# A change to a kernel

A Trainium2 kernel in Tile. Each change is traced through the code before it is run; then its result is given, and at the end why.

## The inputs

From the reference program:

~~~python
D_MODEL = 1024
BATCH = 1
SEQ = 256
DEPTH = 2
GRID_W = 64
CTX_LEN = 256
N_BRANCH = 4
BRANCH_W = 512
GDN_HEADS = 4
GDN_DK = 128
GDN_DV = 128
GDN_CHUNK = 64
SHORT_CONV = 5
CONF_KW = 31
CONF_GROUPS = 4
FFT_GROUPS = 4
SGU_CHUNK = 128
SGU_GROUPS = 4
MOE_GROUPS = 4
MOE_PER_GROUP = 4
N_EXPERTS = MOE_GROUPS * MOE_PER_GROUP
MOE_TOPK = 2
EXPERT_HIDDEN = 512
DN_ALPHA = (2 * DEPTH) ** 0.25
DN_BETA = (8 * DEPTH) ** -0.25
LN_EPS = 1e-6
OFF_Q = 0
OFF_K = OFF_Q + GDN_HEADS * GDN_DK
OFF_V = OFF_K + GDN_HEADS * GDN_DK
OFF_Z = OFF_V + GDN_HEADS * GDN_DV
OFF_A = OFF_Z + GDN_HEADS * GDN_DV
OFF_B = OFF_A + 2 * GDN_HEADS
OFF_CONF = OFF_B + 2 * GDN_HEADS
OFF_FFT = OFF_CONF + 2 * BRANCH_W
OFF_SGU = OFF_FFT + BRANCH_W
OFF_GATE = OFF_SGU + 2 * BRANCH_W
N_IN = OFF_GATE + N_BRANCH * D_MODEL
kernel_name = 'hybrid_gdn_conformer_fnet_sgu_hmoe'
~~~

The reference program's inputs, by name, type and shape:

~~~text
x: float32 [1, 256, 1024]
c: float32 [1, 1024]
ctx: float32 [1, 256, 1024]
c_ctx: float32 [1024]
w_mod: float32 [2, 1024, 6144]
b_mod: float32 [2, 6144]
w_in: float32 [2, 1024, 8720]
b_in: float32 [2, 8720]
gdn_conv_w: float32 [2, 5, 1536]
gdn_a_log: float32 [2, 2, 4]
gdn_dt_bias: float32 [2, 2, 4]
gdn_norm_w: float32 [2, 128]
conf_dw_w: float32 [2, 31, 512]
conf_dw_b: float32 [2, 512]
conf_ln_g: float32 [2, 512]
conf_ln_b: float32 [2, 512]
sgu_ln_g: float32 [2, 512]
sgu_ln_b: float32 [2, 512]
sgu_ws: float32 [2, 4, 128, 128]
sgu_bs: float32 [2, 4, 128]
w_branch: float32 [2, 4, 512, 1024]
w_out: float32 [2, 1024, 1024]
b_out: float32 [2, 1024]
ln1_g: float32 [2, 1024]
ln1_b: float32 [2, 1024]
ln2_g: float32 [2, 1024]
ln2_b: float32 [2, 1024]
router_group_w: float32 [2, 1024, 4]
router_group_b: float32 [2, 4]
router_expert_w: float32 [2, 1024, 16]
router_expert_b: float32 [2, 16]
expert_w_gate: float32 [2, 16, 1024, 512]
expert_w_up: float32 [2, 16, 1024, 512]
expert_w_down: float32 [2, 16, 512, 1024]
~~~

## The kernel

This version passes the check below. Parts that the changes do not touch are left out, as marked.

~~~python
import itertools
import math
from contextlib import ExitStack
import numpy as np
import concourse.bass as bass
import concourse.tile as tile
from concourse import mybir
F32 = mybir.dt.float32
F32R = mybir.dt.float32r
BF16 = mybir.dt.bfloat16
I32 = mybir.dt.int32
AF = mybir.ActivationFunctionType
ALU = mybir.AluOpType
AX = mybir.AxisListType
P = 128
D = 1024
KD = 8
NL = 2
NE = 16
EH = 512
SEQ = 256
EPS = 1e-6
ALPHA = (2 * NL) ** 0.25
PAIRS = ((0, 3), (1, 2))
STEPS = ((0, 0), (1, 0), (1, 1), (0, 1))
O_Q, O_K, O_V, O_Z, O_AB, O_CONF, O_FFT, O_SGU, O_GATE, O_END = (
    0, 512, 1024, 1536, 2048, 2064, 3088, 3600, 4624, 8720)
PART = (("b_cm", 68), ("conv_w", 60), ("norm_w", 1), ("dw_w", 124), ("dw_b", 4), ("cln_g", 4), ("cln_b", 4),
        ("sln_g", 4), ("sln_b", 4), ("b_out", 8))
ROWS = (("dt", 8), ("alog", 8), ("b_ab", 16))
KINDS = ([int(c) for c in "11" "10110101101010"], [int(c) for c in "00" "10101010000000"])
def slot_ranks(kinds):
    heavy = 2
    light = heavy + sum(kinds[2:])
    r = [0, 1]
    for k in kinds[2:]:
        r.append(heavy if k else light)
        heavy, light = heavy + k, light + 1 - k
    return r
SLOT_RANK = [slot_ranks(k) for k in KINDS]
def offsets(spec):
    o, r = 0, {}
    for n, w in spec:
        r[n] = (o, w)
        o += w
    return r, o
PO, NP_ = offsets(PART)
RO, NR_ = offsets(ROWS)
CONST = (("mB", 192), ("A", 512), ("A16", 256), ("mB16", 32), ("nodiag", 64), ("I16", 16), ("bd", 4),
         ("half", 2), ("lvl", 128), ("pre", 256), ("first4", 4), ("key0", 16), ("hoff", 1))
CO, NC_ = offsets(CONST)
CONSTB = (("identb", 128), ("negE", 192), ("posI", 64), ("U", 128), ("meta", 36), ("iota", 128), ("cap", 32))
CB, NCB_ = offsets(CONSTB)
CONSTF = (("cs", 128), ("ct", 256), ("st", 256))
CF, NCF_ = offsets(CONSTF)
def pack(c, spec):
    return np.concatenate([np.asarray(c[n], np.float32).reshape(P, w) for n, w in spec], 1)
# ... lines 58 to 86 left out
    at = 2 * np.pi * ((t * p[None, None, :]) % SEQ) / SEQ
# ... lines 88 to 100 left out
def sincos():
    n, d, gw = SEQ, D, 64
    rows = n // gw
    row = np.broadcast_to(np.arange(rows, dtype=np.float32)[:, None], (rows, gw)).reshape(-1)
    col = np.broadcast_to(np.arange(gw, dtype=np.float32)[None, :], (rows, gw)).reshape(-1)
    q = d // 4
    omega = (np.float32(1.0) / (np.float32(10000.0) ** (np.arange(q, dtype=np.float32) / np.float32(q)))).astype(np.float32)
    def enc(pos):
        a = pos[:, None] * omega[None, :]
        return np.concatenate([np.sin(a), np.cos(a)], -1)
    return np.concatenate([enc(row), enc(col)], -1).astype(np.float32)
# ... lines 112 to 159 left out
class Build:
    RINGS = dict(w=("w", WB), wh=("wh", 4), wl=("wl", 4),
# ... lines 162 to 164 left out
    RINGS_G = dict(vo=("vo", 6), E1=("e1", 3), G1=("e1", 3), G16=("e1", 3), E16=("e1", 3),
                   **{n: ("d2", D2) for n in ("W", "R", "RT", "t1", "vn", "tmp", "o2", "KQ", "Rx", "Ux", "vns", "XU", "wsT", "sbs", "vln")},
                   attnT=("attnT", 2), ZT=("ZT", 2), ktok=("ktok", 2), S=("S", 1), qk=("qk", 1), cx=("cx", 1), RU=("RU", 1), RTU=("RTU", 1), ktmp=("ktmp", 1), k16=("k16", 1), kn16=("kn16", 1))
    RINGS_X = dict(xh=("xh", 1), xl=("xl", 1), merged=("merged", 1), yT=("merged", 1))
    RINGS_W = dict(w2=("w2", 6), xTh=("xT", 4), xTl=("xT", 4), rowt4=("xT", 4), hid=("hid", 2), hidT=("hidT", 2), rowt2=("hidT", 2), ix=("ix", 1), ixd=("ixd", 1), h=("h", 1),
# ... lines 170 to 172 left out
    def __init__(self, tc, a, out, dbg=None):
        self.tc, self.nc, self.a, self.out, self.dbg = tc, tc.nc, a, out, dbg
        self.n = 0
    def nm(self, s):
        self.n += 1
        return f"{s}_{self.n}"
    def sb(self, shape, tag, dtype=F32):
        pool = self.base
        for rings, pl in ((self.RINGS_G, self.poolG), (self.RINGS_X, self.poolX), (self.RINGS_W, self.poolW)):
            if tag in rings:
                pool = pl
                break
        else:
            rings = self.RINGS
        ring, bufs = rings.get(tag, (tag, 1))
        return pool.tile(list(shape), dtype, tag=ring, name=self.nm(tag), bufs=bufs)
    def ps(self, tag="mm"):
        return self.psum.tile([P, 512], F32, tag=tag, name=self.nm("ps" + tag), bufs=4)
    def dump(self, name, ap):
        if self.dbg is not None and name in self.dbg:
            self.nc.sync.dma_start(self.dbg[name], ap)
    def c(self, n):
        o, w = CO[n]
        return self.const[:, o:o + w]
    def cb(self, n):
        o, w = CB[n]
        return self.constb[:, o:o + w]
    def pp(self, n):
        o, w = PO[n]
        return self.part[:, o:o + w]
    def rr(self, n):
        o, w = RO[n]
        return self.rowt[:, o:o + w]
    def run(self):
        tc = self.tc
        with ExitStack() as ctx:
            self.base = ctx.enter_context(tc.tile_pool(name="sb", bufs=1))
            self.poolX = ctx.enter_context(tc.tile_pool(name="x", bufs=1))
            self.poolG = self.poolW = None
            self.psum = ctx.enter_context(tc.tile_pool(name="ps", bufs=4, space=bass.MemoryType.PSUM))
            self.setup()
            for l in range(NL):
                self.layer(l)
    def mm(self, out, lhsT, rhs, start, stop, **k):
        self.nc.tensor.matmul(out, lhsT, rhs, start=start, stop=stop, **k)
    def tr(self, out, in_, p=0):
        self.nc.tensor.transpose(out, in_, self.ident[p:p + in_.shape[0], p:p + in_.shape[0]])
    def tt(self, out, a, b, op=ALU.mult, eng=None):
        (eng or self.nc.vector).tensor_tensor(out, a, b, op)
    def act(self, out, in_, func=AF.Copy, **k):
        self.nc.scalar.activation(out, in_, func, **k)
# ... lines 224 to 245 left out
        self.xs = [[], []]
# ... lines 247 to 254 left out
    def late(self, dst, src):
        self.tc.keep_in_program_order(self.nc.sync.dma_start(dst, src))
    def setup2(self):
        nc = self.nc
        self.late(self.const, self.a["const"])
        self.hbg = self.sb([P, NL, 36], "hbg")
        self.late(self.hbg, self.a["bg"])
        nc.vector.tensor_scalar(self.hbg, self.hbg, 0.5, None, op0=ALU.mult)
        cbf = self.sb([P, NCB_], "xm")
        self.late(cbf, self.a["constb"])
        nc.vector.tensor_copy(self.constb, cbf)
        self.idr = self.sb([4, 4], "idr", F32R)
        self.act(self.idr, self.ident[0:4, 0:4])
    def wload(self, src):
        t = self.sb([P, D], "w")
        self.nc.sync.dma_start(t, src)
        return t
    def split(self, w, pool=False):
        hs = []
        for q in range(2):
            hi, lo = self.sb([P, 512], "wh", F32R), self.sb([P, 512], "wl", F32R)
            self.act(hi, w[:, 512 * q:512 * q + 512])
            self.tt(lo, w[:, 512 * q:512 * q + 512], hi.bitcast(F32), ALU.subtract, eng=self.nc.gpsimd if pool else None)
            hs.append((hi, lo))
        return hs
    def mm3(self, out, sh, sl, mh, ml, first, last):
        self.mm(out, sh, mh, first, False)
        self.mm(out, sh, ml, False, False)
        self.mm(out, sl, mh, False, last)
    def proj(self, l, c, nt, tag="mm"):
        hs = self.split(self.early.pop((l, c), None) or self.wload(self.a["wch"][l, c]))
        pt = self.ps(tag)
        for k in range(KD):
            hi, lo = hs[k // 4]
            s = slice(128 * (k % 4), 128 * (k % 4) + 128)
            self.mm3(pt[:, :nt], hi[:, s], lo[:, s], self.xh[:, k, :nt], self.xl[:, k, :nt], k == 0, k == KD - 1)
        return pt[:, :nt]
    def bias(self, i):
        o = PO["b_cm"][0] + i
        return self.part[:, o:o + 1]
# ... lines 295 to 319 left out
    def mod_tile(self, l, b, hf, k, ring):
        t = self.sb([P, D], ring)
        self.nc.sync.dma_start(t, self.a["wmod"][l, b, hf, k])
        return t
    def mod_group(self, pt, t, g, k):
        m = g % 2
        self.mm(pt[32 * g:32 * g + 32, :], self.silc[:, k, :], t[:, 512 * m:512 * m + 512],
                k == 0, k == KD - 1, tile_position=(0, 32 * g), skip_group_check=True)
    def mod_mm(self, pt, l, b, hf, k, ring):
        t = self.mod_tile(l, b, hf, k, ring)
        for m in range(2):
            self.mod_group(pt, t, 2 * hf + m, k)
# ... lines 332 to 344 left out
        pt = self.ps()
        for cb in range(4):
# ... lines 347 to 356 left out
    def pump(self, n):
        for _ in range(n):
            next(self.bg, None)
    def rsq(self, x, src, scale, bias, eng):
        eng.tensor_scalar(x, src, scale, bias, op0=ALU.mult, op1=ALU.add)
        self.tt(x, x, self.mhalf.to_broadcast(list(x.shape)), ALU.pow, eng=self.nc.gpsimd)
    def norm_stats(self, src, tag):
        nc = self.nc
        st = self.sb([P, 2, 6], tag + "bst")
        ag = self.sb([P, 2], tag + "bag")
        rs = self.sb([P, 1], tag + "brs")
        nc.vector.bn_stats(st[:, 0], src[:, 0:512])
        nc.vector.bn_stats(st[:, 1], src[:, 512:1024])
        nc.vector.bn_aggr(ag, st)
        self.act(rs, ag[:, 1:2], AF.Sqrt, bias=self.eps, scale=1.0)
        nc.vector.reciprocal(rs, rs)
        return ag[:, 0:1], rs
    def norm_rows(self, dst, src, tag=""):
        mu, rs = self.norm_stats(src, tag)
        self.nc.vector.tensor_scalar(dst, src, mu, rs, op0=ALU.subtract, op1=ALU.mult)
    def norm_act(self, dst, src, tag):
        mu, rs = self.norm_stats(src, tag)
        nm = self.sb([P, 1], tag + "nm")
        self.nc.vector.scalar_tensor_tensor(nm, mu, -1.0, rs, op0=ALU.mult, op1=ALU.mult)
        self.act(dst, src, AF.Identity, bias=nm, scale=rs)
    def norm_affine(self, dst, x, g, b, tag, tmp=None):
        mu, rs = self.norm_stats(x, tag)
        t = x if tmp is None else tmp
        self.nc.vector.scalar_tensor_tensor(t, x, mu, g, op0=ALU.subtract, op1=ALU.mult)
        self.nc.vector.scalar_tensor_tensor(dst, t, rs, b, op0=ALU.mult, op1=ALU.add)
    def load_h(self, l, tt, dst, eng=None):
        nc = self.nc
        src = self.hs if l else self.a["h0"]
        nc.gpsimd.dma_start(dst, src[128 * tt:128 * tt + 128, :])
        if l == 0 and tt < 2:
            t = self.sb([P, D], "xm")
            nc.gpsimd.dma_start(t, self.a["pos"][128 * tt:128 * tt + 128, :])
            self.tt(dst, dst, t, ALU.add, eng=eng)
    def mod_start(self):
        self.xh = self.sb([P, KD, 512], "xh", F32R)
        self.xl = self.sb([P, KD, 512], "xl", F32R)
    def mod_in(self, l, s, xs, ks=range(4)):
        nc = self.nc
        for k2 in ks:
            pt = self.ps("mm" if k2 % 2 else "g")
# ... lines 402 to 415 left out
    def mod1(self):
        self.mod_start()
        for k2 in range(4):
            for s in (1, 0):
                self.mod_in(0, s, self.xs[s], (k2,))
    def hilo(self, dst, src, act_src=None):
        self.act(dst[:, 0], src)
        self.tt(dst[:, 1], src, dst[:, 0].bitcast(F32), ALU.subtract)
# ... lines 424 to 426 left out
        for grp, hd in items:
# ... lines 428 to 464 left out
    def qkv_rest(self, l):
        self.qk = self.sb([P, 4, 2, 4, 2, 64], "qk")
        self.vtok = [self.sb([P, 512], "vo") for _ in range(4)]
        order = (1, 2) if l == NL - 1 else (1, 0, 2)
        self.qkv(l, [(g, h) for g in order for h in range(4)])
        for _ in self.npend:
            pass
    def v_out(self, hd, sv):
        pt = self.ps("g")
        svf = sv.rearrange("p s c i -> p (s c i)")
        for tt in range(4):
            self.tr(pt[:, 128 * tt:128 * tt + 128], svf[:, 128 * tt:128 * tt + 128])
        for tt in range(4):
            self.act(self.vtok[tt][:, 128 * hd:128 * hd + 128], pt[:, 128 * tt:128 * tt + 128])
    def qk_norm(self, grp, raws, nseg):
        nc = self.nc
        nt = 256 * nseg
        T = nt // 128
        pt = self.ps("g")
        for hd in range(4):
# ... lines 485 to 490 left out
        pt = self.ps("g")
        for tt in range(T):
# ... lines 493 to 496 left out
        pt = self.ps("g")
        for tt in range(T):
# ... lines 499 to 502 left out
        for hd in range(4):
# ... lines 504 to 513 left out
    def ab_load(self, l):
        w = self.sb([P, KD * 16], "wab")
        self.nc.gpsimd.dma_start(w, self.a["wab"][l].rearrange("p k n -> p (k n)"))
        self.wr = self.sb([P, 2, KD * 16], "wabr", F32R)
        self.hilo(self.wr, w)
    def ab(self, l):
        nc = self.nc
        wr = self.wr
        pt = self.ps()
# ... lines 523 to 527 left out
        pt = self.ps("g")
        for tt in range(4):
# ... lines 530 to 558 left out
        for dst, src in ((self.g, g), (self.beta, b)):
# ... lines 560 to 565 left out
        A = self.c("A").rearrange("p (k n) -> p k n", k=4)
# ... lines 567 to 590 left out
    def kkmat(self, tp, kq):
        pk = self.ps("g")
        seg, pr = tp // 2, tp % 2
        for hd in range(4):
            for hf in range(2):
                ch = self.qk[:, hd, seg, 2 * pr + hf]
                self.mm(pk[64 * hf:64 * hf + 64, 128 * hd:128 * hd + 64 * kq], ch[:, 0, :],
                        ch[:, 0:kq, :].rearrange("p k i -> p (k i)"), True, True, tile_position=(0, 64 * hf))
        return pk.rearrange("p (h k i) -> p h k i", h=4, k=2)
    def gdn_base(self):
        nc = self.nc
        U = self.sb([P, 16, 32], "Ux")
# ... lines 603 to 630 left out
        Q = self.sb([P, 512], "Ux")
        nc.vector.transpose(Q, U.rearrange("p c i -> p (c i)"))
        Qv = Q.rearrange("p (c g r) -> p g c r", c=16, g=2)
        R = self.sb([P, 512], "Ux")
# ... lines 635 to 643 left out
        RT = self.sb([P, 512], "Ux")
# ... lines 645 to 650 left out
    def gdn_pair(self, tp, need_o, home=None):
# ... lines 652 to 657 left out
        A = self.c("A").rearrange("p (k i) -> p k i", k=4)
# ... lines 659 to 664 left out
        XU = self.sb([P, 512], "XU")
# ... lines 666 to 668 left out
        for k in range(nk):
            G = self.sb([P, 4, 64], "G1")
# ... lines 671 to 676 left out
            E = self.sb([P, 4, 64], "E1")
# ... lines 678 to 683 left out
        R, RT = self.sb([P, 512], "Rx"), self.sb([P, 512], "Rx")
        for dst, src in ((R, self.RU), (RT, self.RTU)):
# ... lines 686 to 689 left out
        blocks = [(hf, x) for x in range(8) for hf in range(2)]
        def blockmm(pt, f, first):
            for hf, x in blocks:
                s, c = slice(64 * hf, 64 * hf + 64), slice(64 * x, 64 * x + 64)
                a, b = f(x)
                self.mm(pt[s, c], a[s, c], b[s, c], first, True, skip_group_check=True, tile_position=(64 * hf, 64 * hf))
        for s in range(2):
# ... lines 697 to 699 left out
            W = self.sb([P, 512], "W")
            self.tt(W.rearrange("p (x i) -> p x i", x=8), pt.rearrange("p (x i) -> p x i", x=8), lvl[:, s, None, :].to_broadcast([P, 8, 64]))
            if s == 0:
# ... lines 703 to 709 left out
                R, RT = Rn, RTn
            else:
                p2 = self.ps("g")
                blockmm(p2, lambda x: (W, RT) if x < 4 else (RT, W), True)
                ZT = place(1, "ZT")
# ... lines 715 to 717 left out
        for hd in range(4):
# ... lines 719 to 724 left out
    def gdn_scan(self, seg, prs, S, need_o, need_s):
        nc = self.nc
        for s in range(4):
            pr, hfF = STEPS[s]
            R = prs[pr]
# ... lines 730 to 763 left out
            if upd:
# ... lines 765 to 773 left out
                if first:
                    S = self.sb([P, 2, 4, 128], "S")
# ... lines 776 to 808 left out
    def gdn(self, l, last):
        self.gdn_base()
        self.op = {}
        S = None
        for seg in (1, 0):
# ... lines 814 to 819 left out
            S = self.gdn_scan(seg, prs, S, need_o, seg == 1)
            self.dump(f"S{l}", S)
    def rms_z(self, l, nt):
        nc = self.nc
        T = nt // 128
# ... lines 825 to 835 left out
        for hd in range(4):
# ... lines 837 to 890 left out
    def conf_step(self, nt, n):
        for c in self.conf_conv(n):
            self.posts.append(self.conf_post(nt, c))
        self.posts = [g for g in self.posts if next(g, 0) is None]
    def conf_post(self, nt, c):
# ... lines 896 to 900 left out
        T = nt // 128
        p2 = self.ps()
        for tt in range(T):
# ... lines 904 to 907 left out
        for tt in range(T):
# ... lines 909 to 913 left out
        for tt in range(T):
# ... lines 915 to 917 left out
        for tt in range(T):
# ... lines 919 to 921 left out
    def conf_br(self, l, nt):
        while self.taps or self.posts:
            self.conf_step(nt, len(self.taps))
        br = []
        for c in range(4):
            b = self.sb([P, 2, 512], "br", F32R)
            self.hilo(b[:, :, :nt], self.cx[:, c, :nt])
            br.append(b)
        return br
    def fourier(self, l, nt):
# ... lines 932 to 936 left out
        S = nt // 256
        def project(c):
            pt = self.proj(l, 24 + c, nt)
            x = self.sb([P, 512], "ca")[:, :nt]
            self.act(x, pt, AF.Identity, bias=self.bias(24 + c), scale=1.0)
            return x
        def channels(x):
            As = []
            for s in range(S):
# ... lines 946 to 948 left out
                A = self.sb([P, 2, 2, 128], "fA")
# ... lines 950 to 984 left out
    def sgu(self, l, nt):
        nc = self.nc
        T = nt // 128
# ... lines 988 to 997 left out
        def gelu(i):
            pt = self.proj(l, 28 + i, nt)
            v = self.sb([P, 512], "ca")[:, :nt]
            self.act(v, pt, AF.Gelu_apprx_tanh, bias=self.bias(28 + i), scale=1.0)
            return v
# ... lines 1003 to 1034 left out
        return br
    def merge(self, l, i, br, nt, first):
        nc = self.nc
        for dt in range(8):
# ... lines 1039 to 1056 left out
            if i != 1:
                self.pump(1)
    def row(self, l, kind, i, r, tag="rowt4"):
        t = self.sb([P, D], tag)
        src = self.a["big"][l, i] if kind == "big" else self.mods[l][r, D * i:D * i + D]
        self.nc.gpsimd.dma_start(t, src.partition_broadcast(P))
        return t
    def mix_out(self, l, ntt):
# ... lines 1065 to 1071 left out
        for tt in range(ntt):
            self.load_h(l, tt, self.h[:, tt], nc.gpsimd)
        mh = self.sb([P, KD, 512], "xh", F32R)
# ... lines 1075 to 1086 left out
        def wout(s):
            c = slice(256 * s, 256 * s + 256)
            for dt in range(KD):
                hs = self.split(self.wload(self.a["wout"][l, dt]), pool=s == 0 and ns == 2)
                pt = self.ps()[:, :256]
                for k in range(KD):
                    wh, wl = hs[k // 4]
                    q = slice(128 * (k % 4), 128 * (k % 4) + 128)
                    self.mm3(pt, wh[:, q], wl[:, q], mh[:, k, c], ml[:, k, c], k == 0, k == KD - 1)
                self.act(yT[:, dt, c], pt, AF.Identity, scale=s1[:, dt, s:s + 1], bias=s2[:, dt, s:s + 1])
# ... lines 1097 to 1112 left out
        def logits(tt, x):
            hT = self.sb([P, KD, P], "h2Tt")
            for q in range(2):
                pt = self.ps()
                for k in range(4):
                    self.tr(pt[:, 128 * k:128 * k + 128], x[:, 512 * q + 128 * k:512 * q + 128 * k + 128])
                self.act(hT[:, 4 * q:4 * q + 4, :].rearrange("p k t -> p (k t)"), pt)
            for k in range(KD):
                self.mm(plog[:, 20 * tt:20 * tt + 20], hT[:, k, :], rw[:, k, :], k == 0, k == KD - 1)
        xs = {}
        for s in reversed(range(ns)):
            wout(s)
            for tt in (2 * s, 2 * s + 1):
                xs[tt] = norms(tt)
        for tt in range(2, ntt):
            logits(tt, xs[tt])
        self.pump(1)
        logits(0, xs[0])
        logits(1, xs[1])
        self.pump(3)
        self.plog = plog
        self.dump(f"h1_{l}", self.h[:, :ntt])
    def route(self, l, ntt):
        nc = self.nc
        T = ntt
        v = nc.vector
        lg = self.sb([P, 4, 20], "lg")
        v.tensor_tensor(lg[:, :T], self.plog[:, :20 * T].rearrange("p (t n) -> p t n", t=T), self.rb[:, None, :].to_broadcast([P, T, 20]), ALU.add)
        gl = lg[:, :T, 0:4]
        s4 = lambda n: self.sb([P, 4, 4], n)[:, :T]
        s1 = lambda n: self.sb([P, 4], n)[:, :T]
        b4 = lambda ap: ap[:, :, None].to_broadcast([P, T, 4])
        f4 = self.c("first4")[:, None, :].to_broadcast([P, T, 4])
        def onehot(x, mx, tag):
            o, m = s4(tag), s1(tag + "m")
            v.tensor_tensor(o, x, b4(mx), ALU.is_equal)
            v.tensor_tensor(o, o, f4, ALU.mult)
            v.tensor_reduce(m, o, AX.X, ALU.max)
            v.tensor_tensor(o, o, b4(m), ALU.is_equal)
            return o
        gmx = s1("gmx")
        v.tensor_reduce(gmx, gl, AX.X, ALU.max)
        ohg = onehot(gl, gmx, "ohg")
        tmp = self.sb([P, 4, 16], "rt3")[:, :T]
        v.tensor_tensor(tmp.rearrange("p t (g j) -> p t g j", g=4), lg[:, :T, 4:20].rearrange("p t (g j) -> p t g j", g=4),
                        ohg[:, :, :, None].to_broadcast([P, T, 4, 4]), ALU.mult)
        es = s4("es")
        v.tensor_reduce(es, tmp.rearrange("p t (g j) -> p t j g", g=4), AX.X, ALU.add)
        v1, v2 = s1("v1"), s1("v2")
        v.tensor_reduce(v1, es, AX.X, ALU.max)
        oh1 = onehot(es, v1, "oh1")
        v.scalar_tensor_tensor(es, oh1, -1e30, es, op0=ALU.mult, op1=ALU.add)
        v.tensor_reduce(v2, es, AX.X, ALU.max)
        oh2 = onehot(es, v2, "oh2")
        o12 = s4("o12")
        v.tensor_tensor(o12, oh1, oh2, ALU.add)
        sel = self.sb([P, 4, 16], "selb", BF16)[:, :T]
        v.tensor_tensor(sel.rearrange("p t (g j) -> p t g j", g=4), ohg[:, :, :, None].to_broadcast([P, T, 4, 4]),
                        o12[:, :, None, :].to_broadcast([P, T, 4, 4]), ALU.mult)
        pc = self.ps()
        for tt in range(T):
            for u in range(tt + 1):
                self.mm(pc[:, 16 * tt:16 * tt + 16], self.cb("U") if u == tt else self.onesb, sel[:, u, :], u == 0, u == tt)
        for u in range(T):
            self.mm(pc[:, 64:80], self.onesb, sel[:, u, :], u == 0, u == T - 1)
        posm1 = self.sb([P, 4, 16], "posp")
        v.scalar_tensor_tensor(posm1[:, :T], pc[:, :16 * T].rearrange("p (t e) -> p t e", t=T), 1.0, sel, op0=ALU.add, op1=ALU.mult)
        posm = self.sb([P, 4, 2], "posm")
        v.tensor_scalar(posm[:, :T], posm1[:, :T, 0:2], -1.0, None, op0=ALU.add)
        self.ix, self.m3 = self.sb([P, 16, 2], "ix", I32), self.sb([P, 16, 3], "m3")
        stat = self.stat = self.cb("meta").rearrange("p (t c) -> p t c", t=4)
        self.slots([posm[:, :T, e] for e in range(2)], [stat] * 2, T, self.ix[:, 0:2], self.m3[:, 0:2], not KINDS[l][0])
        cnt = self.sb([P, 16], "cnt")
        v.scalar_tensor_tensor(cnt, pc[:, 64:80], 16.0, self.c("key0"), op0=ALU.mult, op1=ALU.add)
        self.rt = gl, gmx, v1, v2, oh1, oh2, ohg, pc, cnt, posm1
    def rank(self, l):
        v = self.nc.vector
        pc, key = self.rt[-3:-1]
        iota = self.cb("iota")[:, 0:16]
        t3 = self.sb([P, 16, 16], "rt3")
        v.tensor_tensor(t3, key[:, None, :].to_broadcast([P, 16, 16]), key[:, :, None].to_broadcast([P, 16, 16]), ALU.is_gt)
        rank = self.rk = self.sb([P, 16], "rank")
        v.tensor_reduce(rank, t3, AX.X, ALU.add)
        pm = self.sb([P, 16, 16], "rt3")
        v.tensor_tensor(pm, rank[:, None, :].to_broadcast([P, 16, 16]), iota[:, :, None].to_broadcast([P, 16, 16]), ALU.is_equal)
        t3 = self.sb([P, 16, 16], "rt3")
        v.tensor_tensor(t3, pm, pc[:, None, 64:80].to_broadcast([P, 16, 16]), ALU.mult)
        cs = self.cs = self.sb([P, 16], "cs")
        v.tensor_reduce(cs, t3, AX.X, ALU.add)
        v.tensor_tensor(cs, cs, self.cb("cap")[:, 16 * l:16 * l + 16], ALU.subtract)
        mx = self.sb([P, 1], "mx")
        v.tensor_reduce(mx, cs, AX.X, ALU.max)
        self.mxi = self.sb([P, 1], "mxi", I32)
        v.tensor_scalar(self.mxi, mx, 128.0, None, op0=ALU.add)
        t3 = self.sb([P, 16, 16], "rt3")
        v.tensor_tensor(t3, pm, iota[:, None, :].to_broadcast([P, 16, 16]), ALU.mult)
        self.perm = self.sb([P, 16], "perm")
        v.tensor_reduce(self.perm, t3, AX.X, ALU.add)
        self.permi = self.sb([P, 16], "permi", I32)
        v.tensor_copy(self.permi, self.perm)
    def by_rank(self, T):
        v = self.nc.vector
        oh1, oh2, ohg = self.rt[4:7]
        posm1 = self.rt[-1]
        b2 = lambda ap: ap[:, None, :, :].to_broadcast([P, 2, T, 16])
        iota = self.cb("iota")[:, 0:16]
        oe = self.sb([P, 2, 4, 16], "oe")[:, :, :T]
        for i, o in enumerate((oh1, oh2)):
            v.tensor_tensor(oe[:, i].rearrange("p t (g j) -> p t g j", g=4), ohg[:, :, :, None].to_broadcast([P, T, 4, 4]),
                            o[:, :, None, :].to_broadcast([P, T, 4, 4]), ALU.mult)
        t2 = self.sb([P, 2, 4, 16], "rt3")[:, :, :T]
        r12 = self.sb([P, 2, 2, 4], "r12")[:, :, :, :T]
        v.tensor_tensor(t2, oe, b2(posm1[:, :T]), ALU.mult)
        v.tensor_reduce(r12[:, 0], t2, AX.X, ALU.add)
        v.tensor_tensor(t2, oe, self.rk[:, None, None, :].to_broadcast([P, 2, T, 16]), ALU.mult)
        v.tensor_reduce(r12[:, 1], t2, AX.X, ALU.add)
        v.tensor_tensor(oe, iota[:, None, None, :].to_broadcast([P, 2, T, 16]), r12[:, 1, :, :, None].to_broadcast([P, 2, T, 16]), ALU.is_equal)
        v.tensor_tensor(t2, oe, r12[:, 0, :, :, None].to_broadcast([P, 2, T, 16]), ALU.mult)
        ps = self.posm = self.sb([P, 4, 16], "poss")
        v.scalar_tensor_tensor(ps[:, :T], t2[:, 0], -1.0, t2[:, 1], op0=ALU.add, op1=ALU.add)
        return oe
    def weights(self, T, oe):
        nc = self.nc
        v = nc.vector
        s4 = lambda n: self.sb([P, 4, 4], n)[:, :T]
        s1 = lambda n: self.sb([P, 4], n)[:, :T]
        b4 = lambda ap: ap[:, :, None].to_broadcast([P, T, 4])
        gl, gmx, v1, v2 = self.rt[:4]
        stat = self.stat
        tmp = self.sb([P, 4, 16], "rt3")[:, :T]
        gs = s1("gs")
        ex = s4("gex")
        v.tensor_tensor(ex, gl, b4(gmx), ALU.subtract)
        nc.scalar.activation(ex, ex, AF.Exp)
        e2, rc = s1("re2"), s1("rrc")
        v.tensor_tensor(e2, v2, v1, ALU.subtract)
        nc.scalar.activation(e2, e2, AF.Exp)
        v.tensor_reduce(gs, ex, AX.X, ALU.add)
        v.reciprocal(gs, gs)
        v.tensor_scalar(rc, e2, 1.0, None, op0=ALU.add)
        v.reciprocal(rc, rc)
        v.tensor_tensor(rc, rc, gs, ALU.mult)
        v.tensor_tensor(e2, rc, e2, ALU.mult)
        mt = self.meta[:, :T]
        v.tensor_scalar(mt[..., 5], oe[:, 1, :T], -256.0, None, op0=ALU.add)
        for i, w in enumerate((rc, e2)):
            v.tensor_tensor(oe[:, i, :T], oe[:, i, :T], w[:, :, None].to_broadcast([P, T, 16]), ALU.mult)
        v.tensor_tensor(tmp, oe[:, 0, :T], oe[:, 1, :T], ALU.add)
        v.tensor_copy(mt[..., 6], tmp)
        for j in (6, 7):
            v.tensor_tensor(tmp, tmp, mt[..., j], ALU.subtract)
            v.tensor_copy(mt[..., j + 1], tmp)
    def excess(self, l):
        v = self.nc.vector
        iota = self.cb("iota")
        ov, o2 = self.sb([P, 16], "ov"), self.sb([P, 16], "ov2")
        v.tensor_scalar(ov, self.cs, 0.5, None, op0=ALU.is_gt)
        for lim in (128.5, 256.5, 384.5):
            v.tensor_scalar(o2, self.cs, lim, None, op0=ALU.is_gt)
            v.tensor_tensor(ov, ov, o2, ALU.add)
        cum = self.sb([P, 16], "cum")
        t3 = self.sb([P, 16, 16], "rt3")
        v.tensor_tensor(t3, self.c("pre").rearrange("p (a b) -> p a b", a=16), ov[:, None, :].to_broadcast([P, 16, 16]), ALU.mult)
        v.tensor_reduce(cum, t3, AX.X, ALU.add)
        t8 = self.sb([P, 8, 16], "rt3")
        of = self.of = self.sb([P, 3, 8], "of")
        c8 = lambda ap: ap[:, None, :].to_broadcast([P, 8, 16])
        v.tensor_tensor(t8, c8(cum), iota[:, 0:8, None].to_broadcast([P, 8, 16]), ALU.is_le)
        v.tensor_reduce(of[:, 0], t8, AX.X, ALU.add)
        v.tensor_tensor(t8, t8, c8(ov), ALU.mult)
        v.tensor_reduce(of[:, 1], t8, AX.X, ALU.add)
        v.tensor_tensor(of[:, 1], iota[:, 0:8], of[:, 1], ALU.subtract)
        v.tensor_scalar(of[:, 0], of[:, 0], 15.0, None, op0=ALU.min)
        v.tensor_tensor(t8, iota[:, None, 0:16].to_broadcast([P, 8, 16]), of[:, 0, :, None].to_broadcast([P, 8, 16]), ALU.is_equal)
        t9 = self.sb([P, 8, 16], "rt3")
        v.tensor_tensor(t9, t8, c8(self.cb("cap")[:, 16 * l:16 * l + 16]), ALU.mult)
        v.tensor_reduce(of[:, 2], t9, AX.X, ALU.add)
        v.scalar_tensor_tensor(of[:, 1], of[:, 1], 128.0, of[:, 2], op0=ALU.mult, op1=ALU.add)
        v.tensor_tensor(t8, t8, c8(self.perm), ALU.mult)
        v.tensor_reduce(of[:, 2], t8, AX.X, ALU.add)
        self.ofi = self.sb([P, 3, 8], "ofi", I32)
        v.tensor_copy(self.ofi, of)
        self.novi = self.sb([P, 1], "novi", I32)
        v.tensor_copy(self.novi, cum[:, 15:16])
    def slots(self, poss, metas, T, ix, m3, light=False):
        nc = self.nc
        n = len(poss)
        pt = self.ps("g")
        for j, (posm, meta) in enumerate(zip(poss, metas)):
            oh = self.sb([P, 4, P], "oh", BF16)[:, :T]
            for tt in range(T):
                o, i = oh[:, tt], self.cb("iota")
                if light:
                    o, i = o.rearrange("p (h j) -> p h j", h=2), i[:, None, 0:64].to_broadcast([P, 2, 64])
                nc.vector.tensor_scalar(o, i, posm[:, tt:tt + 1], None, op0=ALU.is_equal)
                self.mm(pt[:, 9 * j:9 * j + 9], oh[:, tt, :], meta[:, tt], tt == 0, tt == T - 1)
        nc.vector.tensor_reduce(m3, pt[:, :9 * n].rearrange("p (e a b) -> p e a b", e=n, a=3), AX.X, ALU.add)
        if light:
            nc.vector.tensor_scalar(ix, m3[:, :, 0:2], 2.0, self.c("hoff"), op0=ALU.mult, op1=ALU.add)
        else:
            nc.vector.tensor_scalar(ix, m3[:, :, 0:2], 1024.0, None, op0=ALU.add)
    def light_g(self, ix, T):
        xe = self.sb([P, D], "xe")[:, 0:512]
        self.nc.gpsimd.indirect_dma_start(out=xe, out_offset=None, in_=self.h2s[:, :].rearrange("r (h d) -> (r h) d", h=2),
                                          in_offset=bass.IndirectOffsetOnAxis(ap=ix, axis=0), bounds_check=256 * T - 1, oob_is_err=False)
        return xe
    def light_x(self, xe):
        xT = self.sb([P, KD, P], "xTh")[:, 0:4]
        pt = self.ps("g")
        for k in range(4):
            self.tr(pt[:, 128 * k:128 * k + 128], xe[:, 128 * k:128 * k + 128])
        self.act(xT.rearrange("p k t -> p (k t)"), pt)
        return xT
    def light_hid(self, xT, wsrc):
        pgu = []
        for n in ("expert_w_gate", "expert_w_up"):
            pt = self.ps()
            for u in range(4):
                w = self.wload2(wsrc(n, u))
                for kk in range(2):
                    k = 2 * u + kk
                    for c in range(2):
                        o = 512 * kk + 256 * c
                        self.mm(pt[64 * c:64 * c + 64, 0:256], xT[:, k % 4, 64 * (k // 4):64 * (k // 4) + 64], w[:, o:o + 256],
                                k == 0, k == KD - 1, tile_position=(0, 64 * c), skip_group_check=True)
            pgu.append(pt)
        hid = self.sb([P, EH], "hid")[:, 0:256]
        self.act(hid, pgu[0][:, 0:256], AF.Silu)
        self.tt(hid, hid, pgu[1][:, 0:256])
        pt = self.ps("g")
        for j in range(2):
            self.tr(pt[:, 128 * j:128 * j + 128], hid[:, 128 * j:128 * j + 128])
        hT = self.sb([P, 2, 512], "hidT")[:, 0, 0:256]
        self.nc.vector.tensor_copy(hT, pt[:, 0:256])
        return hT
    def light_out(self, hT, wsrc, w, ix, T):
        py = self.ps()
        for k in range(4):
            t = self.wload2(wsrc("expert_w_down", k))
            o = 128 * (k % 2) + 64 * (k // 2)
            for c in range(2):
                self.mm(py[64 * c:64 * c + 64, :], hT[:, o:o + 64], t[:, 512 * c:512 * c + 512], k == 0, k == 3,
                        tile_position=(0, 64 * c), skip_group_check=True)
        y = self.sb([P, D], "ye")[:, 0:512]
        self.act(y, py, AF.Copy, scale=w)
        self.nc.gpsimd.indirect_dma_start(out=self.ys[:, :].rearrange("r (h d) -> (r h) d", h=2), out_offset=bass.IndirectOffsetOnAxis(ap=ix, axis=0),
                                          in_=y, in_offset=None, bounds_check=512 * T - 1, oob_is_err=False)
    def expert_g(self, ix, T, xe=None):
        xe = self.sb([P, D], "xe") if xe is None else xe
        self.nc.gpsimd.indirect_dma_start(out=xe, out_offset=None, in_=self.h2s[:, :], in_offset=bass.IndirectOffsetOnAxis(ap=ix, axis=0),
                                          bounds_check=128 * T - 1, oob_is_err=False)
        return xe
    def expert_x(self, xe):
        xh = self.sb([P, KD, P], "xTh", F32R)
        xl = self.sb([P, KD, P], "xTl", F32R)
        for q in range(2):
            pt = self.ps("g")
            for k in range(4):
                self.tr(pt[:, 128 * k:128 * k + 128], xe[:, 512 * q + 128 * k:512 * q + 128 * k + 128])
            c = slice(4 * q, 4 * q + 4)
            f = lambda t: t[:, c, :].rearrange("p k t -> p (k t)")
            self.act(f(xh), pt)
            self.tt(f(xl), pt, f(xh).bitcast(F32), ALU.subtract)
        return xh, xl
    def expert_hid(self, x, wsrc):
        xh, xl = x
        pgu = []
        for n in ("expert_w_gate", "expert_w_up"):
            pt = self.ps()
            for u in range(4):
                for kk, (wh, wl) in enumerate(self.split2(self.wload2(wsrc(n, u)))):
                    k = 2 * u + kk
                    self.mm(pt, xh[:, k, :], wh, k == 0, False)
                    self.mm(pt, xl[:, k, :], wh, False, False)
                    self.mm(pt, xh[:, k, :], wl, False, k == KD - 1)
            pgu.append(pt)
        hid = self.sb([P, EH], "hid")
        self.act(hid, pgu[0], AF.Silu)
        self.tt(hid, hid, pgu[1])
        pt = self.ps("g")
        for k in range(4):
            self.tr(pt[:, 128 * k:128 * k + 128], hid[:, 128 * k:128 * k + 128])
        hT = self.sb([P, 2, 512], "hidT", F32R)
        hh, hl = hT[:, 0], hT[:, 1]
        self.act(hh, pt)
        self.tt(hl, pt, hh.bitcast(F32), ALU.subtract)
        return hh, hl
    def expert_out(self, hd, wsrc, w, ix, T, y=None):
        hh, hl = hd
        py = [self.ps(), self.ps()]
        for k in range(4):
            s = slice(128 * k, 128 * k + 128)
            for n, (wh, wl) in enumerate(self.split2(self.wload2(wsrc("expert_w_down", k)))):
                self.mm(py[n], hh[:, s], wh, k == 0, False)
                self.mm(py[n], hl[:, s], wh, False, False)
                self.mm(py[n], hh[:, s], wl, False, k == 3)
        y = self.sb([P, D], "ye") if y is None else y
        for n in range(2):
            self.act(y[:, 512 * n:512 * n + 512], py[n], AF.Copy, scale=w)
        self.nc.gpsimd.indirect_dma_start(out=self.ys[:, :], out_offset=bass.IndirectOffsetOnAxis(ap=ix, axis=0), in_=y, in_offset=None,
                                          bounds_check=256 * T - 1, oob_is_err=False)
    def wload2(self, src):
        if self.hold:
            return self.hold.pop(0)
        r = self.order[self.wi % len(self.order)]
        t = self.sb([P, D], ("w", "w2")[r]) if r < 2 else self.wx[r - 2]
        self.wi += 1
        self.nc.sync.dma_start(t, src)
        return t
    def split2(self, w):
        if self.ready:
            return self.ready.pop(0)
        hs = []
        for q in range(2):
            self.si += 1
            j = self.si % self.sn
            if j < 4:
                hi, lo = self.whx[:, j], self.wlx[:, j]
            else:
                hi, lo = self.sb([P, 512], "wh", F32R), self.sb([P, 512], "wl", F32R)
            self.act(hi, w[:, 512 * q:512 * q + 512])
            self.tt(lo, w[:, 512 * q:512 * q + 512], hi.bitcast(F32), ALU.subtract)
            hs.append((hi, lo))
        return hs
    def moe(self, l, ntt):
        nc, tc = self.nc, self.tc
        T = ntt
        def wsrc(e, dyn):
            def f(n, u):
                if dyn:
                    return self.a[n][l, bass.ds(e, 1), u].rearrange("o p n -> (o p) n")
                return self.a[n][l, e, u]
            return f
        wx = self.sb([P, 8, 512], "xh", F32R)
        self.whx, self.wlx = wx[:, 0:4], wx[:, 4:8]
        w3, w4 = self.sb([P, 4, D], "xl"), self.sb([P, 4, D], "merged")
        self.wx = [w3[:, j] for j in range(4)] + [w4[:, j] for j in range(4)]
        self.wx += [self.h[:, j] for j in range(T, 4)]
        rings = (1, 0, 1, 1, 0, 1, 0, 1, 1, 0, 1) if KINDS[l][0] else (1, 0) * 5 + (1,)
        self.wi, self.order = 0, rings + tuple(range(2, 2 + len(self.wx)))
        kind = KINDS[l]
        srcs = {}
        def wf(e):
            if e not in srcs:
                r = SLOT_RANK[l][e]
                srcs[e] = wsrc(e, False) if e < 2 else wsrc(nc.values_load(self.permi[0:1, r:r + 1], engines=[mybir.EngineType.SP], min_val=0, max_val=NE - 1), True)
            return srcs[e]
        gather = lambda e: (self.expert_g if kind[e] else self.light_g)(self.ix[:, e, 0:1], T)
        getx = lambda e: (self.expert_x if kind[e] else self.light_x)(g.pop(0))
        hid = lambda e, x: (self.expert_hid if kind[e] else self.light_hid)(x, wf(e))
        out = lambda e: (self.expert_out if kind[e] else self.light_out)(hd, wf(e), self.m3[:, e, 2:3], self.ix[:, e, 1:2], T)
        slot = lambda e, p, m: self.slots([p[:, :T, SLOT_RANK[l][e]]], [m], T, self.ix[:, e:e + 1], self.m3[:, e:e + 1], not kind[e])
        self.route(l, T)
        g = [gather(0), gather(1)]
        self.rank(l)
        self.pump(9)
        first = [wsrc(e, False)(n, u) for e in range(2) for n in ("expert_w_gate", "expert_w_up") for u in range(4)]
        first += [wsrc(0, False)("expert_w_down", u) for u in range(4)]
        first = first[:len(self.order)]
        hold = [self.wload2(f) for f in first]
        self.si = -1
        ready = [self.split2(hold[u]) for u in range(4)] if kind[0] else None
        st = self.wi, self.order
        self.wi, self.order = 0, (2, 3, 4, 5)
        self.si, self.sn = -1, 4
        tc.no_sync_barrier()
        most = nc.values_load(self.mxi[0:1, 0:1], min_val=0, max_val=576)
        with tc.If(most > 128):
            self.weights(T, self.by_rank(T))
            self.excess(l)
            nov = nc.values_load(self.novi[0:1, 0:1], min_val=0, max_val=8)
            for j in range(7 if T == 4 else 3):
                with tc.If(nov > j):
                    ev = nc.values_load(self.ofi[0:1, 2, j:j + 1], engines=[mybir.EngineType.SP], min_val=0, max_val=NE - 1)
                    eV = nc.values_load(self.ofi[0:1, 0, j:j + 1], engines=[mybir.EngineType.DVE], min_val=0, max_val=NE - 1)
                    pj = self.sb([P, 4], "pj")[:, :T]
                    nc.vector.tensor_scalar(pj, self.posm[:, :T, bass.ds(eV, 1)].rearrange("p t o -> p (t o)"), self.of[:, 1, j:j + 1], None, op0=ALU.subtract)
                    mj = self.sb([P, 4, 9], "mj", BF16)[:, :T]
                    nc.vector.tensor_copy(mj, self.meta[:, :T, bass.ds(eV, 1)].rearrange("p t o c -> p t (o c)"))
                    ix, m3 = self.sb([P, 1, 2], "ixd", I32), self.sb([P, 1, 3], "m3d")
                    self.slots([pj], [mj], T, ix, m3)
                    x = self.expert_x(self.expert_g(ix[:, 0, 0:1], T, self.wx[4]))
                    hv = self.expert_hid(x, wsrc(ev, True))
                    self.expert_out(hv, wsrc(ev, True), m3[:, 0, 2:3], ix[:, 0, 1:2], T, self.wx[5])
            for t in range(6):
                self.wi, self.order = 0, (2 + t,)
                self.wload2(first[len(rings) + t])
            self.si = -1
            for u in range(2 if kind[0] else 0):
                self.split2(hold[u])
        self.si, self.sn = 2 * 4 - 1, 8
        self.ready = ready
        self.wi, self.order = st
        self.hold = hold
        x, hd = getx(0), None
        oe = self.by_rank(T)
        for e in range(NE):
            if e + 2 < NE:
                slot(e + 2, self.posm, self.meta[:, :T, SLOT_RANK[l][e + 2]] if e else self.stat)
                g.append(gather(e + 2))
            xn = getx(e + 1) if e + 1 < NE else None
            if e == NE - 3:
                rcs = [self.sb([P, 512], "xf") for _ in range(2)]
                for q in range(2):
                    c = slice(512 * q, 512 * q + 512)
                    nc.gpsimd.dma_start(rcs[q][0:2, :], self.a["big"][l, 2:4, c])
                    nc.gpsimd.dma_start(rcs[q][2:4, :], self.mods[l][:, 5 * D + 512 * q:5 * D + 512 * q + 512])
            if e == NE - 1:
                n = self.wi % len(self.order)
                self.wi, self.order = 0, tuple(r for r in self.order[n:] + self.order[:n] if r < 6)
            h2 = hid(e, x)
            if e:
                out(e - 1)
            if e == 0:
                self.weights(T, oe)
                for i in range(3):
                    slot(i, self.posm, self.meta[:, :T, SLOT_RANK[l][i]])
            if e == 1 and l == 0:
                self.prologue(1)
            x, hd = xn, h2
        out(NE - 1)
        rc = self.sb([P, 4, D], "merged")
# ... lines 1535 to 1543 left out
        if l == 0:
            self.mod_start()
            self.ab_load(1)
            self.bg = self.mod_steps(1, (1,), "rowt4", "hid")
        def load(tt):
            r = self.sb([P, D], "w2"), self.sb([P, D], "w2")
            for i, y in enumerate(r):
                nc.sync.dma_start(y, self.ys[256 * tt:256 * tt + 256, :].rearrange("(t i) d -> t i d", i=2)[:, i])
            return r
        ys = [load(0), load(1)]
        for s in range(T // 2):
            xs = []
            for u in range(2):
                tt = 2 * s + u
                ya, yb = ys.pop(0)
                if tt + 2 < T:
                    ys.append(load(tt + 2))
# ... lines 1561 to 1569 left out
                if l == 0:
                    xn = yb
                    self.norm_act(xn, h, f"m{u}")
                    xs.append(xn)
                if s:
                    self.qkv(1, [(0, h) for h in ((0,), (1, 2, 3))[u]])
            if l == 0:
                self.mod_in(1, s, xs)
    modT = {}
    early = {}
    wi = si = 0
    hold = ready = None
    sn = 8
    def prologue(self, l):
        load = self.nc.gpsimd.dma_start
        self.part = self.sb([P, NP_], "part")
        load(self.part, self.a["part"][l])
        self.rowt = self.sb([P, NR_], "rowt")
        load(self.rowt, self.a["rows"][l].partition_broadcast(P))
        self.rw, self.rb = self.sb([P, 160], "rw"), self.sb([P, 20], "rb")
        load(self.rw, self.a["rw"][l])
        load(self.rb, self.a["rb"][l].partition_broadcast(P))
        self.raws = [[], []]
        self.vpend = self.npend = None
    def layer(self, l):
# ... lines 1595 to 1604 left out
        with tc.tile_pool(name=f"g{l}", bufs=1) as self.poolG:
# ... lines 1606 to 1617 left out
            self.conf_in(l, nt, (2, 3))
            self.merge(l, 3, self.sgu(l, nt), nt, False)
            self.merge(l, 0, self.rms_z(l, nt), nt, False)
            br = self.conf_br(l, nt)
        with tc.tile_pool(name=f"w{l}", bufs=1) as self.poolW:
            self.merge(l, 1, br, nt, False)
            self.mix_out(l, ntt)
            self.moe(l, ntt)
def kernel(**inputs):
# ... lines 1627 to 1631 left out
    for n, v in arrs.items():
        arrays[f"in_{n}_dram"] = v
        a[n] = nc.dram_tensor(f"in_{n}_dram", v.shape, mybir.dt.from_np(v.dtype), kind="ExternalInput").ap()
    out = nc.dram_tensor("out_0_dram", (SEQ, D), F32, kind="ExternalOutput").ap()
# ... lines 1636 to 1640 left out
~~~

## The check

Each version is built for the chip and then run in the instruction-level simulator with its race detector on. The run must end, and the outputs must be finite and agree with the reference within bounds. A version can fail by a data race, a semaphore race, a deadlock, NaN or inf, wrong values, a read of memory that it has not written, or a refusal by the build. The simulator fills memory that was never written with NaN and refuses most reads of bytes that still belong to an earlier tile. Tile gives a tile its slot at its first write; tiles of one tag take their slots in the order in which the code first writes them, while other ready work may be reordered; a deadlock over slots is found when the kernel is built.

## Change 1, to the kernel above

~~~diff
--- before.py
+++ after.py
@@ -1131,6 +1131,7 @@
         logits(1, xs[1])
         self.pump(3)
         self.plog = plog
+        self.h2t = xs
         self.dump(f"h1_{l}", self.h[:, :ntt])
     def route(self, l, ntt):
         nc = self.nc
@@ -1182,6 +1183,7 @@
         self.ix, self.m3 = self.sb([P, 16, 2], "ix", I32), self.sb([P, 16, 3], "m3")
         stat = self.stat = self.cb("meta").rearrange("p (t c) -> p t c", t=4)
         self.slots([posm[:, :T, e] for e in range(2)], [stat] * 2, T, self.ix[:, 0:2], self.m3[:, 0:2], not KINDS[l][0])
+        self.posm0 = posm[:, :T, 0]
         cnt = self.sb([P, 16], "cnt")
         v.scalar_tensor_tensor(cnt, pc[:, 64:80], 16.0, self.c("key0"), op0=ALU.mult, op1=ALU.add)
         self.rt = gl, gmx, v1, v2, oh1, oh2, ohg, pc, cnt, posm1
@@ -1316,6 +1318,17 @@
         self.nc.gpsimd.indirect_dma_start(out=xe, out_offset=None, in_=self.h2s[:, :].rearrange("r (h d) -> (r h) d", h=2),
                                           in_offset=bass.IndirectOffsetOnAxis(ap=ix, axis=0), bounds_check=256 * T - 1, oob_is_err=False)
         return xe
+    def light_x0(self, T, xT):
+        oh = self.sb([P, 4, P], "oh")[:, :T, 0:64]
+        for tt in range(T):
+            self.nc.vector.tensor_scalar(oh[:, tt], self.cb("iota")[:, 0:64], self.posm0[:, tt:tt + 1], None, op0=ALU.is_equal)
+        pt = self.ps("g")
+        for k in range(KD):
+            o = 128 * (k % 4) + 64 * (k // 4)
+            for tt in range(T):
+                self.mm(pt[:, o:o + 64], self.h2t[tt][:, 128 * k:128 * k + 128], oh[:, tt], tt == 0, tt == T - 1, skip_group_check=True)
+        self.act(xT.rearrange("p k t -> p (k t)"), pt)
+        return xT
     def light_x(self, xe):
         xT = self.sb([P, KD, P], "xTh")[:, 0:4]
         pt = self.ps("g")
@@ -1323,7 +1336,7 @@
             self.tr(pt[:, 128 * k:128 * k + 128], xe[:, 128 * k:128 * k + 128])
         self.act(xT.rearrange("p k t -> p (k t)"), pt)
         return xT
-    def light_hid(self, xT, wsrc):
+    def light_hid(self, xT, wsrc, hT=None):
         pgu = []
         for n in ("expert_w_gate", "expert_w_up"):
             pt = self.ps()
@@ -1342,7 +1355,7 @@
         pt = self.ps("g")
         for j in range(2):
             self.tr(pt[:, 128 * j:128 * j + 128], hid[:, 128 * j:128 * j + 128])
-        hT = self.sb([P, 2, 512], "hidT")[:, 0, 0:256]
+        hT = self.sb([P, 2, 512], "hidT")[:, 0, 0:256] if hT is None else hT
         self.nc.vector.tensor_copy(hT, pt[:, 0:256])
         return hT
     def light_out(self, hT, wsrc, w, ix, T):
@@ -1412,8 +1425,8 @@
         self.nc.gpsimd.indirect_dma_start(out=self.ys[:, :], out_offset=bass.IndirectOffsetOnAxis(ap=ix, axis=0), in_=y, in_offset=None,
                                           bounds_check=256 * T - 1, oob_is_err=False)
     def wload2(self, src):
-        if self.hold:
-            return self.hold.pop(0)
+        if isinstance(src, tuple):
+            return src[0]
         r = self.order[self.wi % len(self.order)]
         t = self.sb([P, D], ("w", "w2")[r]) if r < 2 else self.wx[r - 2]
         self.wi += 1
@@ -1426,7 +1439,7 @@
         for q in range(2):
             self.si += 1
             j = self.si % self.sn
-            if j < 4:
+            if j < 4 and self.whx is not None:
                 hi, lo = self.whx[:, j], self.wlx[:, j]
             else:
                 hi, lo = self.sb([P, 512], "wh", F32R), self.sb([P, 512], "wl", F32R)
@@ -1437,17 +1450,23 @@
     def moe(self, l, ntt):
         nc, tc = self.nc, self.tc
         T = ntt
+        held = {}
         def wsrc(e, dyn):
             def f(n, u):
                 if dyn:
                     return self.a[n][l, bass.ds(e, 1), u].rearrange("o p n -> (o p) n")
-                return self.a[n][l, e, u]
+                return held.pop((e, n, u), self.a[n][l, e, u])
             return f
-        wx = self.sb([P, 8, 512], "xh", F32R)
-        self.whx, self.wlx = wx[:, 0:4], wx[:, 4:8]
+        if KINDS[l][0]:
+            wx = self.sb([P, 8, 512], "xh", F32R)
+            self.whx, self.wlx = wx[:, 0:4], wx[:, 4:8]
         w3, w4 = self.sb([P, 4, D], "xl"), self.sb([P, 4, D], "merged")
         self.wx = [w3[:, j] for j in range(4)] + [w4[:, j] for j in range(4)]
         self.wx += [self.h[:, j] for j in range(T, 4)]
+        if not KINDS[l][0]:
+            self.whx = None
+            w5 = self.sb([P, 4, D], "xh")
+            self.wx += [w5[:, j] for j in range(3)]
         rings = (1, 0, 1, 1, 0, 1, 0, 1, 1, 0, 1) if KINDS[l][0] else (1, 0) * 5 + (1,)
         self.wi, self.order = 0, rings + tuple(range(2, 2 + len(self.wx)))
         kind = KINDS[l]
@@ -1463,13 +1482,16 @@
         out = lambda e: (self.expert_out if kind[e] else self.light_out)(hd, wf(e), self.m3[:, e, 2:3], self.ix[:, e, 1:2], T)
         slot = lambda e, p, m: self.slots([p[:, :T, SLOT_RANK[l][e]]], [m], T, self.ix[:, e:e + 1], self.m3[:, e:e + 1], not kind[e])
         self.route(l, T)
-        g = [gather(0), gather(1)]
+        g = [gather(0), gather(1)] if kind[0] else [gather(1)]
+        x0 = None if kind[0] else self.light_x0(T, w5[:, 3, 0:512].rearrange("p (k t) -> p k t", k=4))
         self.rank(l)
         self.pump(9)
-        first = [wsrc(e, False)(n, u) for e in range(2) for n in ("expert_w_gate", "expert_w_up") for u in range(4)]
-        first += [wsrc(0, False)("expert_w_down", u) for u in range(4)]
-        first = first[:len(self.order)]
+        keys = [(e, n, u) for e in range(2) for n in ("expert_w_gate", "expert_w_up") for u in range(4)]
+        keys += [(e, "expert_w_down", u) for e in range(2) for u in range(4)]
+        keys = keys[:len(self.order)]
+        first = [wsrc(e, False)(n, u) for e, n, u in keys]
         hold = [self.wload2(f) for f in first]
+        held.update((k, (t,)) for k, t in zip(keys, hold))
         self.si = -1
         ready = [self.split2(hold[u]) for u in range(4)] if kind[0] else None
         st = self.wi, self.order
@@ -1477,6 +1499,7 @@
         self.si, self.sn = -1, 4
         tc.no_sync_barrier()
         most = nc.values_load(self.mxi[0:1, 0:1], min_val=0, max_val=576)
+        h0 = None if kind[0] else self.light_hid(x0, wf(0), w5[:, 3, 512:768])
         with tc.If(most > 128):
             self.weights(T, self.by_rank(T))
             self.excess(l)
@@ -1500,11 +1523,11 @@
             self.si = -1
             for u in range(2 if kind[0] else 0):
                 self.split2(hold[u])
+        hold = None
         self.si, self.sn = 2 * 4 - 1, 8
         self.ready = ready
         self.wi, self.order = st
-        self.hold = hold
-        x, hd = getx(0), None
+        x, hd = getx(0) if x0 is None else x0, None
         oe = self.by_rank(T)
         for e in range(NE):
             if e + 2 < NE:
@@ -1520,7 +1543,7 @@
             if e == NE - 1:
                 n = self.wi % len(self.order)
                 self.wi, self.order = 0, tuple(r for r in self.order[n:] + self.order[:n] if r < 6)
-            h2 = hid(e, x)
+            h2 = h0 if e == 0 and h0 is not None else hid(e, x)
             if e:
                 out(e - 1)
             if e == 0:
@@ -1578,7 +1601,7 @@
     modT = {}
     early = {}
     wi = si = 0
-    hold = ready = None
+    ready = None
     sn = 8
     def prologue(self, l):
         load = self.nc.gpsimd.dma_start
~~~

### Trace

1. The diff, hunk by hunk.
- `mix_out`: keeps `xs` alive as `self.h2t`.
- `route`: keeps `posm[:, :T, 0]` as `self.posm0`.
- `light_x0` (new): fp32 tile of tag "oh", one PSUM "g" tile, 8·T matmuls, one ACT copy into `xT`.
- `light_hid`: optional destination `hT`.
- `wload2`: the hold queue goes; a tuple returns its tile.
- `split2`: uses `whx` only when it is not None.
- `moe`: `held` dictionary; layer 1 gets `w5` [P,4,D] fp32 on ring "xh" instead of `wx`; three more `self.wx` entries; `gather(0)` replaced by `light_x0`; keys extended; `h0` computed before the `If`; `hold = None`.
- Class attribute `hold` removed.

2. Which layer changes. `KINDS[0][0]` is 1 and `KINDS[1][0]` is 0, so the new path is layer 1. The output has SEQ = 256 rows and the loop is `7 if T == 4 else 3`, which points to T = 2 there; `layer` is left out. With T = 2, `wx` has 4+4+2+3 = 13 entries and `order` 11+13 = 24, equal to the 24 keys. Before: 21 entries, 20 loads.

3. Layer 0. `order` has 11+8 = 19 entries, so keys are 16 gate/up plus (0, down, 0..2), as before. Consumption is hid(0), hid(1), out(0), the old queue order. (0, down, 3) falls to the default address and loads with `wi` = 19. `first` is built before `held.update`, so the reloads in the `If` get plain addresses. Layer 0 is unchanged.

4. Placement in layer 1. `rings = (1, 0) * 5 + (1,)`: hold 0..10 take six "w2" tiles (6 bufs) and five "w" tiles. Holds 0..7 are expert 0 gate/up, 8..10 expert 1 gate u0..2. Holds 11..23 go to wx[0..12]: w3[0..3] = e1 gate u3, e1 up u0..2; w4[0] = e1 up u3; w4[1..3] and h[2] = e0 down; h[3], w5[0..2] = e1 down. Could the `If` destroy held weights? Inside it `self.order` is (2,3,4,5), that is wx[0..3], and `expert_g`/`expert_out` use wx[4], wx[5]. The loop `self.wload2(first[len(rings) + t])` for t = 0..5 restores first[11..16] into wx[0..5]. wx[6..12] are not named in the `If`.

5. `whx = None` inside the `If`. Is there a slot hazard? In layer 1 `split2` now allocates `wh`/`wl` ring tiles (4 bufs each) within nested `If` blocks: 24 pairs per block. A pair is written by `self.act(hi, ...)` and the subtraction after it and is read by three matmuls directly afterwards, so pair 5 needs only pair 1's readers, which are inside the same block. `ready` is None in layer 1, so no tile of that ring lives across the `If`. In `expert_out`, `py[0]`, `py[1]` are "mm" tiles with the same lifetimes as before.

6. `w5` on ring "xh" (1 buf). Size 4·1024·4 = 16384 bytes, equal to [P,8,512] fp32r. Its first write waits for `mh`, whose printed readers are the `wout` matmuls in `mix_out`, earlier in the code. Columns: `x0` is `w5[:, 3, 0:512]`, `h0` is `w5[:, 3, 512:768]`, weights sit in j = 0..2; all disjoint, each written before it is read. After the first pass `wi` = 24 wraps to order[0]; wx[12] is rewritten only in program order after out(1) has been traced, since 8+12·k loads follow: hid(2) takes entries 0..7, and out(1), traced right after it, reads the held tiles.

7. Ring reuse after wrap. hid(2) loads order[0..7] = w2,w,w2,w,w2,w,w2,w. These need holds 0..7 released. `h0` pops keys (0, gate/up, u) from `held`, and `hold = None` drops the list. Their last reader is `h0`'s matmuls; release follows the accessors. Holds 8..10 are read by hid(1), earlier. No cycle there.

8. `light_x0` and PSUM bits. One bank, eight groups, k = 0..7 at o = 0,128,256,384,64,192,320,448, width 64, last column 511. Each group runs tt = 0 with start, tt = 1 without, back to back. The Trainium skill, page "PSUM — Partial Sum Buffer", states that a first matmul clears the bits of the bank but not the data, and that matmuls complete in program order. Group k finishes before group k+1 clears, so finished sums stay. All 512 columns by 128 partitions are written before the ACT read.

9. Values. out[d, i] = Σ_token x[token, 128k+d]·oh[token, i], lhsT fp32 [128,128], rhs fp32 [128,64] with unit step. `light_hid` reads `xT[:, k % 4, 64 * (k // 4):...]`, column 128·(k%4)+64·(k//4), matching `o`. The old path gathered half rows: partition 64h+j holds features 512h.., transposed to the same layout. `posm1` is (count+1)·sel, so `posm` is −1 for unselected tokens and never equals iota 0..63. Empty slots give zero columns, finite. Whether `xs[tt]` equals the rows in `h2s` is decided in `norms`, left out; `logits` feeds the same `xs` to the router, which fits.

10. Lifetime of `xs[0]`, `xs[1]`. Their last read moves from `logits` to `light_x0`, after `route`. Between lie `self.pump(3)`, the allocations `w3`, `w4`, `w5`, `route` and `gather(1)`, which allocates one "xe". The ring of `xs` is in `norms`, left out. In layer 0 four `xs` live together and two gathers follow; in layer 1 two `xs` plus one gather live together. `gather(1)` is traced before `light_x0`, and its tile is consumed only after the `If`; `light_x0` depends on `posm0` and `xs`, not on that gather, so even a gather that waited for an `xs` slot would be served once the matmuls finish.

11. Tag "oh". The fp32 tile is 4·128·4 = 2048 bytes against 1024 for bf16. The total cannot be formed, because the ring tables are partly left out. The previous "oh" tiles are read by the matmuls in `slots`, earlier on TensorE. The vector instruction has the operands of the one in `slots`, with an fp32 SBUF output.

12. PSUM "mm" slots before the `If`. `pc` is held in `self.rt`, last read in `rank`; `plog` is last read in `route`. `h0` takes two "mm" tiles and one "g" tile, all finished by `tensor_copy(hT, ...)`. Four bufs suffice. `g` holds [gather(1)]; at e = 0 gather(2) is appended and `getx(1)` pops gather(1), the right one. `out(0)` at e = 1 uses `hd` = `h0` and the `ix`, `m3` rewritten by `slot(0..2)`.

13. Weighing. No printed line yields a certain fault. The riskiest new access is the eight started groups in one bank, closed by the inner `for tt in range(T)` completing each group before the next start. Remaining risks are the larger "oh" tile, ring tiles inside the `If`, and the unseen ring of `xs`. The forecast is a pass.

Verdict before the run: it passes the check (chance of passing: 66 in 100).

### Result

The version passed the check. It also gave the right result on a Trainium2 chip.

## Why change 1 passed

A near version deadlocked:

~~~text
DeadlockException: Deadlock detected!
Tile hidT_3447_18172 (needed by I-17904, BassTileConditionalBlock from kernel.py::1504) is waiting for a slot of tag 'hidT' of pool 'w1' (bufs=2); only 1 of that tag's slots is held (by hidT_3382_17902), but this control-flow block can't start until as many are free as its body uses.
If the tiles on a line above must be live at the same time, raise bufs= for their tag or give some of them another tag.
  line 1660, in kernel: with tile.TileContext(nc) as tc:
~~~

From that version to this one:

~~~diff
--- before.py
+++ after.py
@@ -1319,6 +1319,5 @@
                                           in_offset=bass.IndirectOffsetOnAxis(ap=ix, axis=0), bounds_check=256 * T - 1, oob_is_err=False)
         return xe
-    def light_x0(self, T):
-        xT = self.sb([P, KD, P], "xTh")[:, 0:4]
+    def light_x0(self, T, xT):
         oh = self.sb([P, 4, P], "oh")[:, :T, 0:64]
         for tt in range(T):
@@ -1338,5 +1337,5 @@
         self.act(xT.rearrange("p k t -> p (k t)"), pt)
         return xT
-    def light_hid(self, xT, wsrc):
+    def light_hid(self, xT, wsrc, hT=None):
         pgu = []
         for n in ("expert_w_gate", "expert_w_up"):
@@ -1357,5 +1356,5 @@
         for j in range(2):
             self.tr(pt[:, 128 * j:128 * j + 128], hid[:, 128 * j:128 * j + 128])
-        hT = self.sb([P, 2, 512], "hidT")[:, 0, 0:256]
+        hT = self.sb([P, 2, 512], "hidT")[:, 0, 0:256] if hT is None else hT
         self.nc.vector.tensor_copy(hT, pt[:, 0:256])
         return hT
@@ -1468,5 +1467,5 @@
             self.whx = None
             w5 = self.sb([P, 4, D], "xh")
-            self.wx += [w5[:, j] for j in range(4)]
+            self.wx += [w5[:, j] for j in range(3)]
         rings = (1, 0, 1, 1, 0, 1, 0, 1, 1, 0, 1) if KINDS[l][0] else (1, 0) * 5 + (1,)
         self.wi, self.order = 0, rings + tuple(range(2, 2 + len(self.wx)))
@@ -1485,5 +1484,5 @@
         self.route(l, T)
         g = [gather(0), gather(1)] if kind[0] else [gather(1)]
-        x0 = None if kind[0] else self.light_x0(T)
+        x0 = None if kind[0] else self.light_x0(T, w5[:, 3, 0:512].rearrange("p (k t) -> p k t", k=4))
         self.rank(l)
         self.pump(9)
@@ -1501,5 +1500,5 @@
         tc.no_sync_barrier()
         most = nc.values_load(self.mxi[0:1, 0:1], min_val=0, max_val=576)
-        h0 = None if kind[0] else hid(0, x0)
+        h0 = None if kind[0] else self.light_hid(x0, wf(0), w5[:, 3, 512:768])
         with tc.If(most > 128):
             self.weights(T, self.by_rank(T))
~~~

The most fragile place is the result `h0`, written before `with tc.If(most > 128)` and last read by `out(0)` after it. The message gives the rule: a control-flow block "can't start until as many are free as its body uses". The body's `expert_hid` allocates "hidT" tiles under `for j in range(7 if T == 4 else 3)`, at least three, on the ring `hidT=("hidT", 2)`, so the block asks for both slots.

In the near version `h0 = ... hid(0, x0)` let `light_hid` allocate its own `self.sb([P, 2, 512], "hidT")`. One slot was held by hidT_3382_17902, which is that `h0`, whose reader follows the block: `nm` counts every tile, and the body names 64 tiles before its first "hidT", so the first "hidT" of the body is number 3382 + 65 = 3447. That tile, hidT_3447_18172, could not get its slot and the build stopped.

The passing version keeps the same allocation line but bypasses it for this call: `self.light_hid(x0, wf(0), w5[:, 3, 512:768])` with `if hT is None else hT`. `h0` now lives in `w5` on ring "xh", and the body allocates nothing there in layer 1: `self.whx = None` sends `split2` to "wh" and "wl". `range(3)` keeps `w5[:, 3]` out of the weight rotation, so no load overwrites it. The remaining "hidT" allocations of `light_hid` come after the block. Whether moving `x0` off "xTh" was also needed: not run.

The trace in hindsight. Steps 5, 6 and 8 carried the pass. Step 6 placed `h0` in `w5[:, 3, 512:768]` but checked only overlap and the order of writes and reads, not that this keeps a "hidT" slot free across the `If`; step 13 ranked the PSUM bank as riskiest instead.

Step 7 stands: no later line in layer 1 reads holds 0..7, since `range(2 if kind[0] else 0)` is empty there. 

Steps 2, 9, 10 and 11 rested on left-out lines (T = 2, `norms`, ring tables). The result settles the larger "oh" tile, the "wh"/"wl" tiles inside the `If` and the ring of `xs`.

To carry over. When a change moves a producer in front of a `tc.If` and leaves its reader behind it, list each tile alive across the block and compare its tag's free slots with what the body allocates from that tag.
